# A change to a kernel

A Trainium2 kernel in raw Bass. Each change is traced through the code before it is run; then its result is given, and at the end why.

## The inputs

From the reference program:

~~~python
D_MODEL = 2048
BATCH = 1
SEQ = 256
DEPTH = 1
GRID_W = 64
NA_HEAD_DIM = 64
NA_WIDTH = D_MODEL // 2
NA_HEADS = NA_WIDTH // NA_HEAD_DIM
NA_WIN_ROWS = 8
NA_WIN_COLS = 16
HG_KEY_DIM = 128
HG_VAL_DIM = 128
HG_WIDTH = D_MODEL // 2
HG_HEADS = HG_WIDTH // HG_VAL_DIM
HG_KEY_WIDTH = HG_HEADS * HG_KEY_DIM
HG_CHUNK = 64
N_BRANCHES = 2
NORM_EPS = 1e-6
IN_COLS = 4 * NA_WIDTH + 3 * HG_KEY_WIDTH + 2 * HG_WIDTH + N_BRANCHES * D_MODEL
kernel_name = "hybrid_natten_hgrn2_gated_merge_encoder"
_drawn_inputs = setup_inputs
def setup_inputs(seed: int = 0) -> dict:
    key = jax.random.key(seed)
    ks = jax.random.split(key, 11)
    f32 = jnp.float32
    nrm = lambda k, s: jax.random.normal(k, s, f32)
    x = nrm(ks[0], (BATCH, SEQ, D_MODEL))
    norm_pre_w = 1.0 + 0.02 * nrm(ks[1], (DEPTH, D_MODEL))
    w_in = nrm(ks[2], (DEPTH, D_MODEL, IN_COLS)) * D_MODEL ** -0.5
    b_gate = 0.02 * nrm(ks[3], (DEPTH, N_BRANCHES * D_MODEL))
    na_rel_bias = 0.1 * nrm(ks[4], (DEPTH, NA_HEADS, 2 * NA_WIN_ROWS - 1, 2 * NA_WIN_COLS - 1))
    hg_lb_logits = 0.5 * nrm(ks[5], (DEPTH + 1, 2, HG_KEY_WIDTH))
    hg_norm_w = 1.0 + 0.02 * nrm(ks[6], (DEPTH, HG_WIDTH))
    w_branch = nrm(ks[7], (DEPTH, NA_WIDTH + HG_WIDTH, D_MODEL)) * NA_WIDTH ** -0.5
    w_out = nrm(ks[8], (DEPTH, D_MODEL, D_MODEL)) * D_MODEL ** -0.5
    norm_post_w = 1.0 + 0.02 * nrm(ks[9], (DEPTH, D_MODEL))
    return {"x": x, "norm_pre_w": norm_pre_w, "w_in": w_in, "b_gate": b_gate,
            "na_rel_bias": na_rel_bias, "hg_lb_logits": hg_lb_logits, "hg_norm_w": hg_norm_w,
            "w_branch": w_branch, "w_out": w_out, "norm_post_w": norm_post_w}
def setup_inputs(seed=0):
    import zlib
    import numpy as np
    out = dict(_drawn_inputs(seed))
    spreads = {}
    factors = {'b_gate': 8.0, 'na_rel_bias': 12.269, 'hg_norm_w': 11.446, 'norm_post_w': 11.275}
    for name, (base, spread) in spreads.items():
        noise = np.random.default_rng([zlib.crc32(name.encode()), seed]).standard_normal(out[name].shape)
        drawn = base * np.exp(spread * noise) if base else spread * noise
        out[name] = __import__('jax').numpy.asarray(drawn.astype(out[name].dtype))
    for name, factor in factors.items():
        out[name] = (out[name] * factor).astype(out[name].dtype)
    return out
~~~

## The kernel

This version passes the check below. Parts that the changes do not touch are left out, as marked.

~~~python
from contextlib import ExitStack
import concourse.bass as bass
from concourse import mybir
ALU = mybir.AluOpType
ACT = mybir.ActivationFunctionType
AX = mybir.AxisListType
F32 = mybir.dt.float32
F32R = mybir.dt.float32r
U32 = mybir.dt.uint32
P = 128
T = 256
D = 2048
KT = D // P
NG = 8
GRID_W = 64
ROWS = T // GRID_W
HEAD = 64
WIN_C = 16
BIAS_R, BIAS_C = 15, 31
HALF_W = GRID_W // 2
SPAN = 40
EDGE = SPAN - HALF_W
REACH = SPAN + EDGE
KEYS = ROWS * SPAN
BLANK = T - KEYS
EPS = 1e-6
NEG = -1e30
IN_SLOTS = 10
TAIL_GATES = (24, 25, 27, 28, 29, 30, 26, 31)
I_SLOTS = (30, 31)
TAIL = len(TAIL_GATES)
PRE_BLOCKS = 4
N_PRE = 4 * PRE_BLOCKS
M_IN = NG * IN_SLOTS + TAIL
N_IN = N_PRE + M_IN
N_BR = D // P
LAST_BLOCK = 3
RAW = 4
HALVES = 4
SHARED_BLOCKS = ((0, 2), (0, 3), (1, 2))
LEVELS = 8
EARLY_LEVELS, LATE_LEVELS = (0, 1, 2), (3, 4, 5, 6)
STRIP = 32
WARM_UP = 6
KEEP_WARM = 2
FIRST_K = 4
NSLOT_Q, NSLOT_K, NSLOT_Z, NSLOT_F, NSLOT_B, NSLOT_HQ, NSLOT_G0, NSLOT_G1, NSLOT_G2, NSLOT_HZ = range(10)
COL_TILE = {NSLOT_Q: 0, NSLOT_K: 8, NSLOT_Z: 24, NSLOT_F: 40, NSLOT_B: 48, NSLOT_HQ: 32, NSLOT_HZ: 64}
V_TILE, I_TILE, GATE_TILE = 16, 56, 72
V_HOME, I_HOME = 3, 5
class Steps:
    def __init__(self, sem, per_group):
        self.sem, self.per_group, self.base, self.k = sem, per_group, 0, 0
    def begin(self, g):
        self.base, self.k = g * self.per_group, 0
    def resume(self, g):
        self.base = g * self.per_group
    def done(self, instruction):
        instruction.then_inc(self.sem, 1)
        self.k += 1
    def settle(self, engine, but=0):
        engine.wait_ge(self.sem, self.base + (self.k - but))
    def end(self):
        assert self.k == self.per_group, (self.k, self.per_group)
def encoder_layer(nc, x, norm_pre_w, w_in, b_gate, na_rel_bias, hg_lb_logits, hg_norm_w, w_branch,
# ... lines 66 to 69 left out
    with ExitStack() as ctx:
        def sb(name, shape, dt=F32):
            return ctx.enter_context(nc.sbuf_tensor(name, shape, dt))
        def sem(name):
            return ctx.enter_context(nc.semaphore(name))
# ... lines 75 to 91 left out
        prob, prob_t = wide[:, 0:2, :], wide[:, 2:4, :]
# ... lines 93 to 97 left out
        scores_t = sb("scores_t", [P, 4 * P])
        block = sb("block", [P, 7, P])
        win = sb("win", [P, 2, SPAN])
        first_rows = bias_m[:, :, :, :].rearrange("p u a k -> p (u a k)")
# ... lines 102 to 120 left out
        psum = ctx.enter_context(nc.psum_tensor("psum", [P, 8, 512], F32))
        bank = [psum[:, i, :] for i in range(8)]
        ps_s, ps_pt, ps_o, ps_tr = bank[0:4]
        ps_proj, ps_lvl = bank[4:6], bank[6:8]
        ps_heads = (ps_s, ps_pt)
        near_slot = [ps_lvl[i // 2][:, (i % 2) * T:(i % 2 + 1) * T] for i in range(4)]
        def dec_of(level):
            if level in LATE_LEVELS:
                both = wide[:, level - LATE_LEVELS[0], :]
                return both[:, 0:T], both[:, T:2 * T]
            b = level if level in EARLY_LEVELS else 0
            return q_dec[:, b, :], k_dec[:, b, :]
        turn_bank = (None, *bank[1:4], bank[7], bank[0], bank[6], bank[1])
        first_turned = (bank[0], bank[6])
# ... lines 135 to 168 left out
        max_ready, exp_ready, prob_ready = sem("max_ready"), sem("exp_ready"), sem("prob_ready")
        pt_done, pt_taken = sem("pt_done"), sem("pt_taken")
        pv_done, nz_tanh = sem("pv_done"), sem("nz_tanh")
        oa_ready, oa_hi, oa_lo = sem("oa_ready"), sem("oa_hi"), sem("oa_lo")
# ... lines 173 to 185 left out
        scaled = sem("scaled")
        def wait(engine, semaphore, value):
            if isinstance(value, int) and value <= 0:
                return
            engine.wait_ge(semaphore, value)
        def grid_rows(ap, t):
            return ap[0].rearrange("(r u c) d -> u c r d", r=ROWS, u=2)[t]
        def store(engine, t, c):
            engine.dma_start(grid_rows(out, t)[:, :, c * 512:(c + 1) * 512],
                             o_tok[:, t, c * 512:(c + 1) * 512]).then_inc(out_stored, 16)
        def made(g, s):
            return g * IN_SLOTS + (s + 1)
        def raw_count(n4, r):
            return n4 * 16 + (16 if r > 1 else 0)
        def place(g, s):
            n = g * IN_SLOTS + (N_PRE + s)
            return n, n % RAW, raw_count(n // RAW, n % RAW)
        def early_place(n):
            return n, n % RAW, raw_count(n // RAW, n % RAW)
        def token_tiles(home, c, t):
            first = big[:, 12 * c + home, t * P:(t + 1) * P]
            return bass.AP(first.tensor, first.offset, [list(first.ap[0]), [3 * T, 4], [1, P]])
        def by_columns(ap):
            return ap.rearrange("p (c r) -> p r c", r=ROWS)
        def by_rows(ap):
            return ap.rearrange("p (r c) -> p r c", r=ROWS)
        def first_key(v):
            return BLANK * (1 - v)
        def prob_keys(a, v, k, n):
            start = KEYS * (1 - v) + k
            return prob_n[:, a, start:start + n]
        def at(ap, i):
            if isinstance(i, int):
                return ap[:, i]
            return ap[:, bass.ds(i, 1)].rearrange("p a b -> p (a b)")
        def block_columns(ap, c):
            return ap[:, 512 * c:512 * (c + 1)] if isinstance(c, int) else ap[:, bass.ds(c * 512, 512)]
        def column(ap, i):
            return ap[:, i:i + 1] if isinstance(i, int) else ap[:, bass.ds(i, 1)]
        def both_tiles(ap):
            return bass.AP(ap.tensor, ap.offset, [list(ap.ap[0]), [3 * P, 2], [1, P]])
        blk = ctx.enter_context(nc.Block())
        @blk.sync
        def _(sp):
            def load(r, src, n):
                wait(sp, lo_ready, n * 2 - 2 * RAW + 2)
                dst = raw[:, r, :]
                k = src.shape[1]
                sp.dma_start(dst.rearrange("p (k c) -> p k c", k=k), src).then_inc(raw_landed[r], 16)
            def load_bias(g):
                wait(sp, bias_ready, g * 4)
                for rq in range(ROWS):
                    for a in range(2):
                        src = bass.AP(na_rel_bias.tensor,
                                      (g * 2 + a) * (BIAS_R * BIAS_C) + (7 - rq) * BIAS_C + 15 - (REACH - 1 - EDGE),
                                      [[1, HALF_W], [BIAS_C, ROWS], [1, REACH]])
                        dst = bias_raw[ROWS - 1 - rq:P:ROWS, a * ROWS:(a + 1) * ROWS, :]
                        sp.dma_start(dst, src).then_inc(bias_landed, 16)
            def time_order(g):
                if g == 0:
                    sp.wait_ge(block_taken, 2 * PRE_BLOCKS)
                wait(sp, hg_out, g - 1)
                for u in range(2):
                    for r in range(ROWS):
                        src = big[r:P:ROWS, g * 3 + I_HOME, u * P:(u + 1) * P]
                        row = (r % 2) * GRID_W + u * HALF_W
                        dst = big[row:row + HALF_W, I_SLOTS[g % 2], (r // 2) * P:(r // 2 + 1) * P]
                        sp.dma_start(dst, src).then_inc(i_landed, 16)
            def group(g):
                for s in range(IN_SLOTS):
                    if s == 1:
                        load_bias(g)
                    if s == 4:
                        time_order(g)
                    col = g + COL_TILE[s] if s in COL_TILE else g * 3 + (GATE_TILE + s - NSLOT_G0)
                    n, r, _ = place(g, s)
                    load(r, w_in_v[:, :, col * P:col * P + P], n)
            def load_x(first_k, last_k, t, landed):
                cols = slice(first_k * P, last_k * P)
                sp.dma_start(x_tok[:, t, cols], grid_rows(x, t)[:, :, cols]).then_inc(landed, 16)
            def early(n):
                c, r = n // 4, n % 4
                col = (V_TILE if c < 2 else I_TILE) * P + (c % 2) * 512
                src = w_in_v[:, 4 * r:4 * r + 4, col:col + 512]
                load(r, src, n)
            def first_weights(k):
                sp.dma_start(raw[:, k // FIRST_K, 512 * (k % FIRST_K):512 * (k % FIRST_K + 1)],
                             w_in_v[:, k, V_TILE * P:V_TILE * P + 512]).then_inc(first_landed[k], 16)
# ... lines 274 to 297 left out
            for jj in range(0, N_BR // RAW):
                for r in range(RAW):
                    load(r, w_branch_v[:, :, bass.ds(jj * (RAW * P) + r * P, P)], jj * RAW + (N_IN + r))
            for c in range(0, 4):
                for r in range(4):
                    load(r, w_out_v[:, 4 * r:4 * r + 4, bass.ds(c * 512, 512)], c * RAW + (N_IN + N_BR + r))
            for i, (t, c) in enumerate(((0, 0), (0, 1), (1, 0), (1, 1), (1, 3))):
                sp.wait_ge(out_ready, i + 1)
# ... lines 306 to 308 left out
        def _(pool):
# ... lines 310 to 314 left out
            for i in range(7):
                n = 1 << i
                v = block[:, i, :].rearrange("p (b w) -> p b w", w=n)
                src = ones[:, :].rearrange("p (b w) -> p b w", w=n)
                nc.gpsimd.affine_select(out=v, in_=src, compare_op=ALU.is_ge, fill=0.0, base=0,
# ... lines 320 to 338 left out
            def mask_bias(g):
                pool.wait_ge(bias_landed, g * 128 + 128)
                wait(pool, s_taken, g * 2)
                for v in range(2):
                    w = win[:, v:v + 1, :].to_broadcast([P, ROWS, SPAN])
                    for a in range(2):
                        rows = bias_raw[:, a * ROWS:(a + 1) * ROWS, EDGE * v:EDGE * v + SPAN]
                        nc.gpsimd.tensor_tensor(by_columns(bias_m[:, v, a, :]), rows, w, ALU.add).then_inc(bias_ready, 1)
            pool.wait_ge(rows_ready, 1)
            def power(g):
                pool.wait_ge(ms_ready, g + 1)
                nc.gpsimd.tensor_tensor(hg_rst, hg_ms, neg_half.to_broadcast([P, 2]), ALU.pow).then_inc(rst_ready, 1)
# ... lines 351 to 355 left out
            def out_power(t):
                pool.wait_ge(msq2_ready, t + 1)
                nc.gpsimd.tensor_tensor(rstd[:, t:t + 1], msq[:, t:t + 1], neg_half, ALU.pow).then_inc(rstd2_ready, 1)
            def add_scaled(i):
                t, c = SHARED_BLOCKS[i]
                pool.wait_ge(scaled, i + 1)
                v = block_columns(o_tok[:, t, :], c)
                nc.gpsimd.tensor_tensor(v, v, block_columns(x_tok[:, t, :], c), ALU.add).then_inc(pool_out_ready, 1)
            out_power(0)
            add_scaled(0)
            out_power(1)
            add_scaled(1)
            add_scaled(2)
        @blk.scalar
        def _(act):
            def split_hi(n, r, landed, h):
                if isinstance(n, int) and n == 1:
                    for k in range(2):
                        act.wait_ge(first_landed[FIRST_K + 2 * h + k], 16)
                elif h == 0:
                    act.wait_ge(raw_landed[r], landed)
                wait(act, half_used, n * 2 + h - HALVES + 1)
                nc.scalar.activation(w_hi[:, (2 * r + h) % HALVES, :], raw[:, r, 1024 * h:1024 * (h + 1)],
                                     ACT.Copy).then_inc(hi_ready, 1)
            def split_tile(n, r, landed):
                split_hi(n, r, landed, 0)
                split_hi(n, r, landed, 1)
            def split_next(n, n4, r):
                r1, c1 = (r + 1) % RAW, n4 + (r + 1) // RAW
                split_tile(n + 1, r1, raw_count(c1, r1))
            def take_part(n, b):
                act.wait_ge(half_used, n * 2 + 2)
                nc.scalar.activation(part[:, b, :], ps_proj[b][:, T:2 * T], ACT.Copy).then_inc(part_ready, 1)
            def gate_tanh(i, g, s):
                act.wait_ge(tile_out, made(g, s))
                v = at(gates, i)
                nc.scalar.activation(v, v, ACT.Tanh, scale=0.5, bias=column(half_bg, i)).then_inc(gate_ready, 1)
            def tanh_half(v, g, s, semaphore):
                act.wait_ge(tile_out, made(g, s))
                nc.scalar.activation(v[0], v[1], ACT.Tanh, scale=0.5).then_inc(semaphore, 1)
            def exp_head(g, a):
                act.wait_ge(max_ready, g * 2 + a + 1)
                for u in range(2):
                    v = prob[:, a, u * T:u * T + KEYS]
                    i = 2 * a + u
                    nc.scalar.activation(v, v, ACT.Exp, bias=nmax[:, i:i + 1],
                                         accum_out=rsum[:, i:i + 1]).then_inc(exp_ready, 1)
            def take_prob_t(g, a):
                act.wait_ge(pt_done, g * 2 + a + 1)
                nc.scalar.activation(prob_t[:, a, BLANK:BLANK + 2 * KEYS], ps_pt[:, BLANK:BLANK + 2 * KEYS],
                                     ACT.Copy).then_inc(pt_taken, 1)
            def attention(g, s):
                if s == 2:
                    act.wait_ge(tile_out, made(g, NSLOT_K))
                    nc.scalar.activation(qk_hi, na[:, 0:2, :].rearrange("p a b -> p (a b)"),
                                         ACT.Copy).then_inc(qk_hi_ready, 1)
                if s == 3:
                    exp_head(g, 0)
                if s == 4:
                    tanh_half((na_th, na_z), g, NSLOT_Z, nz_tanh)
                    tanh_half((f_in, f_in), g, NSLOT_F, f_tanh)
                if s == 5:
                    tanh_half((suf_b, suf_b), g, NSLOT_B, b_tanh)
                    exp_head(g, 1)
                if s == 6:
                    take_prob_t(g, 0)
                if s == 7:
                    take_prob_t(g, 1)
                    gate_tanh(g * 3, g, NSLOT_G0)
                if s == 8:
                    gate_tanh(g * 3 + 1, g, NSLOT_G1)
                if s == 9:
                    gate_tanh(g * 3 + 2, g, NSLOT_G2)
            def out_square(g):
                act.wait_ge(hg_out, g + 1)
                for i in range(2):
                    nc.scalar.activation(o_sq[:, i * P:(i + 1) * P], ps_tr[:, i * P:(i + 1) * P], ACT.Square,
                                         accum_out=hg_ss[:, i:i + 1]).then_inc(ss_done, 1)
            def out_scale(g):
                act.wait_ge(rst_ready, g + 1)
                for i in range(2):
                    nc.scalar.activation(o_h[:, i * P:(i + 1) * P], ps_tr[:, i * P:(i + 1) * P], ACT.Copy,
                                         scale=hg_rst[:, i:i + 1]).then_inc(o_scaled, 1)
            def hgrn_hi(g):
                act.wait_ge(ob_ready, g + 1)
                nc.scalar.activation(at(branch_hl, g + NG)[:, 0:T], o_h, ACT.Copy).then_inc(ob_hi, 1)
            def previous(g, s):
                if s == 0:
                    tanh_half((hth, hz), g - 1, NSLOT_HZ, hz_tanh)
                    act.wait_ge(oa_ready, g)
                    nc.scalar.activation(at(branch_hl, g - 1)[:, 0:T], na_th, ACT.Copy).then_inc(oa_hi, 1)
                if s == 6:
                    out_square(g - 1)
                if s == 7:
                    out_scale(g - 1)
                if s == 9:
                    hgrn_hi(g - 1)
            def group(g, first):
                for s in range(IN_SLOTS):
                    split_tile(*place(g, s + 1))
                    if first and s == 0:
                        take_block(PRE_BLOCKS - 1)
                    if not first:
                        previous(g, s)
                    attention(g, s)
                    take_part(place(g, s)[0], s % 2)
            def first_split_hi(k):
                act.wait_ge(first_landed[k], 16)
                nc.scalar.activation(w_hi[:, k // 2, 512 * (k % 2):512 * (k % 2) + 512],
                                     raw[:, 0, 512 * k:512 * (k + 1)],
                                     ACT.Copy).then_inc(hi_ready if k % 2 else first_w_hi, 1)
            def first_hi(t):
                act.wait_ge(xt_done, t + 1)
                for k in range(2):
                    nc.scalar.activation(x_hl[:, k, t * P:(t + 1) * P], first_turned[t][:, k * P:(k + 1) * P], ACT.Copy,
                                         scale=norm_w[:, k:k + 1]).then_inc(xhi_ready, 1)
            def x_hi(k):
                act.wait_ge(xt_done, k // 2 + 2)
                nc.scalar.activation(x_hl[:, k, 0:T], turn_bank[k // 2][:, (k % 2) * T:(k % 2 + 1) * T], ACT.Copy,
                                     scale=norm_w[:, k:k + 1]).then_inc(xhi_ready, 1)
            def square(side):
                wait(act, ss_ready, 2 * side)
                for t in range(2):
                    if side == 0:
                        act.wait_ge(x_first_landed[t], 16)
                    act.wait_ge(x_landed[side][t], 16)
                    nc.scalar.activation(squares[t], x_tok[:, t, side * (D // 2):(side + 1) * (D // 2)], ACT.Square,
                                         accum_out=ssq[:, 2 * side + t:2 * side + t + 1]).then_inc(ss_ready, 1)
            def take_block(c):
                act.wait_ge(half_used, 8 * (c + 1))
                if c == 0:
                    act.wait_ge(rstd_ready, 1)
                for t in range(2):
                    src = bank[4 + 2 * (c % 2) + t].rearrange("p (g c) -> p g c", g=4)
                    nc.scalar.activation(token_tiles(V_HOME if c < 2 else I_HOME, c % 2, t), src, ACT.Copy,
                                         scale=rstd[:, t:t + 1]).then_inc(block_taken, 1)
            def act_hi(i):
                act.wait_ge(xs_ready, i + 1)
                nc.scalar.activation(act_hl[:, 2 * i:2 * i + 2, 0:T], x_pair[i % 2], ACT.Copy).then_inc(act_hi_ready, 1)
            rows = ((0, hg_lb_logits.rearrange("l d (h c) -> (l d h) c", c=P)),
                    (32, b_gate.rearrange("o (h c) -> (o h) c", c=P)),
# ... lines 497 to 500 left out
            act.wait_ge(norm_turned, 1)
            nc.scalar.activation(norm_w, ps_norm, ACT.Copy).then_inc(norm_ready, 1)
            act.wait_ge(norm_ready, 1)
            for t in range(2):
# ... lines 505 to 514 left out
            act.wait_ge(vec_turned, 1)
            nc.scalar.activation(vec[:, 0:72], ps_vec, ACT.Copy).then_inc(vec_ready, 1)
            square(0)
            for h in range(2):
# ... lines 519 to 544 left out
            def take_branch(n, b, j):
                act.wait_ge(half_used, n * 2 + 1)
                wait(act, y_sum, j)
                nc.scalar.activation(part[:, 0, :], ps_proj[b][:, T:2 * T], ACT.Copy).then_inc(part_ready, 1)
                act.wait_ge(half_used, n * 2 + 2)
                nc.scalar.activation(part[:, 1, :], ps_lvl[b][:, T:2 * T], ACT.Copy).then_inc(part_ready, 1)
            def split_y(j, b):
                act.wait_ge(y_sum, j + 1)
                nc.scalar.activation(at(act_hl, j)[:, 0:T], y_sums[b], ACT.Copy,
                                     scale=0.5).then_inc(y_hi, 1)
# ... lines 555 to 571 left out
            def block_square(c, t, early=0):
                act.wait_ge(half_used, c * (2 * RAW) + (2 * (N_IN + N_BR + RAW) - early))
                nc.scalar.activation(hg[:, 2 * t:2 * t + 2, :].rearrange("p a b -> p (a b)"), at(psum, c * 2 + t),
                                     ACT.Square, accum_out=column(ssq, c + 4 * t)).then_inc(block_sq, 1)
# ... lines 576 to 583 left out
            def scale(i):
                t, c = SHARED_BLOCKS[i]
                act.wait_ge(rstd2_ready, t + 1)
                nc.scalar.activation(block_columns(o_tok[:, t, :], c), bank[c * 2 + t], ACT.Copy,
                                     scale=rstd[:, t:t + 1]).then_inc(scaled, 1)
# ... lines 589 to 599 left out
        def _(dve):
            take_s = Steps(take_step, LEVELS - 2)
            na_s, hg_s, ob_s = Steps(na_step, 3), Steps(hg_step, 2 * 2 + 1 + 2 * (LEVELS - 1)), Steps(ob_step, 1)
            def split_lo(n, r, h):
                dve.wait_ge(hi_ready, n * 2 + h + 1)
                i = (2 * r + h) % HALVES
                nc.vector.tensor_tensor(w_lo[:, i, :], raw[:, r, 1024 * h:1024 * (h + 1)],
                                        w_hi[:, i, :].bitcast(F32), ALU.subtract).then_inc(lo_ready, 1)
            def split_tile(n, r):
                split_lo(n, r, 0)
                split_lo(n, r, 1)
            def split_next(n, r):
                split_tile(n + 1, (r + 1) % RAW)
            def take_tile(g, s, dst):
                b = s % 2
                dve.wait_ge(part_ready, made(g, s))
                src, prt = ps_proj[b][:, 0:T], part[:, b, :]
                if dst is na_q:
                    dst = na_q[:, ::-1]
                elif dst is f_in or dst is suf_b or dst is hq:
                    dst, src, prt = by_rows(dst), by_columns(src), by_columns(prt)
                nc.vector.tensor_tensor(dst, src, prt, ALU.add).then_inc(tile_out, 1)
            def scores_and_max(g, a, near=False):
# ... lines 623 to 626 left out
                if a == 0:
                    dve.wait_ge(bias_ready, g * 4 + 4)
                def live(ap):
                    return ap.rearrange("p (u k) -> p u k", u=2)[:, :, 0:KEYS]
                pv = live(prob[:, a, :])
# ... lines 632 to 659 left out
            def gate_constants(v, keep, key, semaphore, g, direction):
                dve.wait_ge(semaphore, g + 1)
                i = g + 8 * direction
                hg_s.done(nc.vector.tensor_scalar(key, v, column(half_shut, i), column(half_open, i),
                                                  ALU.mult, ALU.add))
                hg_s.done(nc.vector.tensor_scalar(keep, v, column(half_open, i), column(mid, i), ALU.mult, ALU.add))
            def sides(left, right, half, left_at=0, right_at=None, spread=1):
                start = left.offset + left_at
                step = right.offset + (half if right_at is None else right_at) - start
                return bass.AP(left.tensor, start, [list(left.ap[0]), [2 * half, T // (2 * half)], [step, 2], [spread, half]])
            def grow(half, taken=None):
                if taken is not None:
                    take_s.settle(dve)
                hg_s.done(nc.vector.tensor_tensor(sides(suf_f, pre_b, half), sides(suf_f, pre_b, half),
                                                  sides(pre_f, suf_b, half, 2 * half - 1, 0, 0), ALU.mult))
                if taken is not None:
                    take_near(taken)
                hg_s.settle(dve)
                hg_s.done(nc.vector.tensor_tensor(sides(suf_b, pre_f, half), sides(suf_b, pre_f, half),
                                                  sides(suf_b, pre_f, half, half, half - 1, 0), ALU.mult))
            def decayed(g, level, taken=None):
                half = 1 << level
                hg_s.settle(dve)
                if level > 0:
                    dve.wait_ge(dec_ready, g * 8 + level)
                    grow(half // 2, taken)
                    hg_s.settle(dve)
                q_out, k_out = dec_of(level)
                nc.vector.tensor_tensor(sides(q_out, q_out, half), sides(hq, hq, half), sides(suf_b, pre_f, half), ALU.mult)
                nc.vector.tensor_tensor(sides(k_out, k_out, half), sides(key_f, key_b, half),
                                        sides(suf_f, pre_b, half), ALU.mult).then_inc(dec_ready, 1)
            def take_nearest(g):
                take_s.begin(g)
                dve.wait_ge(lvl_done, g * 3 + 1)
                take_s.done(nc.vector.tensor_copy(both_tiles(scores_t[:, :]),
                                                  near_slot[1].rearrange("p (a t) -> p a t", a=2)))
# ... lines 696 to 707 left out
            def last_near():
                dve.wait_ge(lvl_done, NG * 3 - 1)
                dve.wait_ge(lvl_taken, NG * 3 - 2)
                for level in LATE_LEVELS:
                    nc.vector.memset(small[:, 120:121], 0.0)
                    take_near(level)
                    if level != LATE_LEVELS[-1]:
                        take_s.settle(dve)
                take_s.end()
            def take_far(g):
                dve.wait_ge(lvl_done, g * 3 + 3)
                nc.vector.tensor_copy(scores_t[:, P:3 * P], ps_tr[:, 0:T]).then_inc(lvl_taken, 1)
            def attention(g, s, first=False):
                if s == 2:
                    dve.wait_ge(qk_hi_ready, g + 1)
                    nc.vector.tensor_tensor(qk_lo, na[:, 0:2, :].rearrange("p a b -> p (a b)"), qk_hi.bitcast(F32),
                                            ALU.subtract).then_inc(qk_lo_ready, 1)
                if s == 3:
                    na_s.begin(g)
                    wait(dve, lvl_done, g * 3 - 1)
                    scores_and_max(g, 0, not first)
                if s == 4:
                    normalise(g, 0, not first)
                    if not first:
                        take_far(g - 1)
                if s == 5:
                    scores_and_max(g, 1)
                    hg_s.begin(g)
                    gate_constants(f_in, pre_f, key_f, f_tanh, g, 0)
                if s == 6:
                    normalise(g, 1)
                    gate_constants(suf_b, suf_b, key_b, b_tanh, g, 1)
                    nc.vector.memset(suf_f, 1.0)
                    nc.vector.memset(pre_b, 1.0)
                    hg_s.settle(dve)
                    hg_s.done(nc.vector.tensor_tensor(key_s, key_f, key_b, ALU.add))
                    dve.wait_ge(tile_out, made(g, NSLOT_HQ))
                    decayed(g, 0)
                if s == 7:
                    decayed(g, 1)
                if s == 8:
                    decayed(g, 2)
                if s == 9:
                    take_nearest(g)
                    dve.wait_ge(nz_tanh, g + 1)
                    take_s.settle(dve)
                    na_s.done(nc.vector.scalar_tensor_tensor(out=na_th, in0=na_th, scalar=1.0, in1=na_z,
                                                             op0=ALU.add, op1=ALU.mult))
                    take_near(0)
                    dve.wait_ge(pv_done, g + 1)
                    take_s.settle(dve)
                    na_s.settle(dve)
                    nc.vector.scalar_tensor_tensor(out=na_th, in0=na_th, scalar=0.5, in1=ps_o[:, 0:T][:, ::-1], op0=ALU.mult,
                                                   op1=ALU.mult).then_inc(oa_ready, 1)
                    take_near(1)
            def attention_lo(g):
                dve.wait_ge(oa_hi, g + 1)
                nc.vector.tensor_tensor(at(branch_hl, g)[:, T:2 * T], na_th,
                                        at(branch_hl, g)[:, 0:T].bitcast(F32), ALU.subtract).then_inc(oa_lo, 1)
            def mean_square(g):
                dve.wait_ge(ss_done, g * 2 + 2)
                nc.vector.tensor_scalar(hg_ms, hg_ss, 1.0 / P, EPS, ALU.mult, ALU.add).then_inc(ms_ready, 1)
            def hgrn_out(g):
                ob_s.begin(g)
                dve.wait_ge(hz_tanh, g + 1)
                ob_s.done(nc.vector.scalar_tensor_tensor(out=hth, in0=hth, scalar=1.0, in1=hz, op0=ALU.add,
                                                         op1=ALU.mult))
                ob_s.settle(dve)
                ob_s.end()
                dve.wait_ge(o_turned, g + 1)
                nc.vector.scalar_tensor_tensor(out=o_h, in0=ps_tr[:, T:2 * T], scalar=column(half_hgw, g), in1=hth,
                                               op0=ALU.mult, op1=ALU.mult).then_inc(ob_ready, 1)
            def hgrn_lo(g):
                dve.wait_ge(ob_hi, g + 1)
                nc.vector.tensor_tensor(at(branch_hl, g + NG)[:, T:2 * T], o_h,
                                        at(branch_hl, g + NG)[:, 0:T].bitcast(F32), ALU.subtract).then_inc(ob_lo, 1)
            def previous(g, s):
                if s == 0:
                    hg_s.resume(g - 1)
                    dve.wait_ge(pt_done, g * 2)
                    take_s.resume(g - 1)
                    decayed(g - 1, 3, 2)
# ... lines 790 to 802 left out
            def link(ins):
                nonlocal links
                ins.then_inc(setup_step, 1)
                links += 1
                dve.wait_ge(setup_step, links)
# ... lines 808 to 822 left out
            def level_masks():
                dve.wait_ge(const_step, 3 + 14)
                for level in range(1, 7):
                    same = block[:, level, :]
                    if level < 6:
                        ins = nc.vector.tensor_tensor(same, block[:, level + 1, :], same, ALU.subtract)
                    else:
                        ins = nc.vector.tensor_scalar(same, same, -1.0, 1.0, ALU.mult, ALU.add)
                    ins.then_inc(masks_ready, 1)
            tile_dst = {NSLOT_Q: na_q, NSLOT_K: na_k, NSLOT_Z: na_z, NSLOT_F: f_in, NSLOT_B: suf_b, NSLOT_HQ: hq,
                        NSLOT_HZ: hz}
            def group(g, first):
                for s in range(IN_SLOTS):
                    split_tile(*place(g, s + 1)[0:2])
                    if not first:
                        previous(g, s)
                    attention(g, s, first)
                    if s == 6 and not first:
                        mean_square(g - 1)
                    take_tile(g, s, tile_dst[s] if s in tile_dst else at(gates, g * 3 + (s - NSLOT_G0)))
            def first_lo(t):
                dve.wait_ge(xhi_ready, 2 * t + 2)
                for k in range(2):
                    nc.vector.scalar_tensor_tensor(out=x_hl[:, k, T + t * P:T + (t + 1) * P],
                                                   in0=first_turned[t][:, k * P:(k + 1) * P],
                                                   scalar=norm_w[:, k:k + 1],
                                                   in1=x_hl[:, k, t * P:(t + 1) * P].bitcast(F32),
                                                   op0=ALU.mult, op1=ALU.subtract).then_inc(xn_ready, 1)
            def x_lo(k):
                dve.wait_ge(xhi_ready, k - k % 2 + 4)
                nc.vector.scalar_tensor_tensor(out=x_hl[:, k, T:2 * T],
                                               in0=turn_bank[k // 2][:, (k % 2) * T:(k % 2 + 1) * T],
                                               scalar=norm_w[:, k:k + 1], in1=x_hl[:, k, 0:T].bitcast(F32),
                                               op0=ALU.mult, op1=ALU.subtract).then_inc(xn_ready, 1)
            def rstd_set_up():
                dve.wait_ge(ss_ready, 4)
                link(nc.vector.tensor_tensor(ssum, ssq[:, 0:2], ssq[:, 2:4], ALU.add))
                nc.vector.tensor_scalar(msq, ssum, 1.0 / D, EPS, ALU.mult, ALU.add).then_inc(msq_ready, 1)
            def make_turner():
                dve.wait_ge(rstd_ready, 1)
                dve.wait_ge(const_step, 5)
                for t in range(2):
                    nc.vector.tensor_scalar(turner[:, t, :], block[:, 0, :], rstd[:, t:t + 1], None,
                                            ALU.mult).then_inc(turner_ready, 1)
            def scale_pair(i):
                v = x_pair[i % 2]
                rows = rstd_rows[:, 0:T]
                rows = bass.AP(rows.tensor, rows.offset, [list(rows.ap[0]), [0, 2], [1, T]])
                nc.vector.tensor_tensor(v, x_hl[:, 2 * i:2 * i + 2, 0:T].bitcast(F32),
                                        x_hl[:, 2 * i:2 * i + 2, T:2 * T].bitcast(F32), ALU.add).then_inc(xs_step, 1)
                dve.wait_ge(xs_step, i + 1)
                nc.vector.tensor_tensor(v, v, rows, ALU.mult).then_inc(xs_ready, 1)
            def act_lo(i):
                dve.wait_ge(act_hi_ready, i + 1)
                nc.vector.tensor_tensor(act_hl[:, 2 * i:2 * i + 2, T:2 * T], x_pair[i % 2],
                                        act_hl[:, 2 * i:2 * i + 2, 0:T].bitcast(F32), ALU.subtract).then_inc(act_ready, 1)
            def first_split_lo(k):
                dve.wait_ge(hi_ready if k % 2 else first_w_hi, k // 2 + 1)
                half = slice(512 * (k % 2), 512 * (k % 2) + 512)
                nc.vector.tensor_tensor(w_lo[:, k // 2, half], raw[:, 0, 512 * k:512 * (k + 1)],
                                        w_hi[:, k // 2, half].bitcast(F32),
                                        ALU.subtract).then_inc(lo_ready if k % 2 else first_w_lo, 1)
# ... lines 885 to 931 left out
            def merge(b, j):
                ya, yb = hz, hth
                for i, (y, ps) in enumerate(((ya, ps_proj[b]), (yb, ps_lvl[b]))):
                    dve.wait_ge(part_ready, j * 2 + (M_IN + i + 1))
                    nc.vector.tensor_tensor(y, ps[:, 0:T], part[:, i, :], ALU.add).then_inc(y_step, 1)
                for i, y in enumerate((ya, yb)):
                    dve.wait_ge(y_step, j * 4 + i + 1)
                    nc.vector.scalar_tensor_tensor(out=y, in0=at(gates, j + N_BR * i), scalar=1.0, in1=y,
                                                   op0=ALU.add, op1=ALU.mult).then_inc(y_step, 1)
                dve.wait_ge(y_step, j * 4 + 4)
                nc.vector.tensor_tensor(y_sums[b], ya, yb, ALU.add).then_inc(y_sum, 1)
            def split_y(j, b):
                dve.wait_ge(y_hi, j + 1)
                nc.vector.scalar_tensor_tensor(out=at(act_hl, j)[:, T:2 * T], in0=y_sums[b], scalar=0.5,
                                               in1=at(act_hl, j)[:, 0:T].bitcast(F32), op0=ALU.mult,
                                               op1=ALU.subtract).then_inc(y_ready, 1)
# ... lines 948 to 958 left out
            def weigh(c, t):
                dve.wait_ge(block_sq, c * 2 + t + 1)
                nc.vector.tensor_tensor(at(psum, c * 2 + t), at(psum, c * 2 + t),
                                        block_columns(post_w, c), ALU.mult).then_inc(out_taken, 1)
# ... lines 963 to 970 left out
            def out_mean_square(t):
                dve.wait_ge(block_sq, 2 * LAST_BLOCK + t + 1)
                nc.vector.tensor_reduce(ssum[:, t:t + 1], ssq[:, 4 * t:4 * t + 4], AX.X, ALU.add).then_inc(fin_step, 1)
                dve.wait_ge(fin_step, t + 1)
                nc.vector.tensor_scalar(msq[:, t:t + 1], ssum[:, t:t + 1], 1.0 / D, EPS, ALU.mult,
                                        ALU.add).then_inc(msq2_ready, 1)
            def add_residual(t, c):
                nc.vector.scalar_tensor_tensor(out=block_columns(o_tok[:, t, :], c), in0=bank[c * 2 + t],
                                               scalar=rstd[:, t:t + 1],
                                               in1=block_columns(x_tok[:, t, :], c), op0=ALU.mult,
                                               op1=ALU.add).then_inc(out_ready, 1)
# ... lines 982 to 990 left out
            for c in (0, 1, 3):
                if c == 3:
                    dve.wait_ge(out_taken, 8)
                add_residual(1, c)
        @blk.tensor
        def _(pe):
            def project(n, r, sums, operand, between):
                def half(h):
                    return (2 * r + h) % HALVES, [(8 * h + kk, slice(kk * P, (kk + 1) * P)) for kk in range(8)]
                whole = sums[0] is sums[1]
                for h in range(2):
# ... lines 1002 to 1005 left out
                    for k, w in blocks:
                        nc.tensor.matmul(sums[h][:, :], w_hi[:, i, w], operand[:, k, :], start=k == 0 if whole else k % 8 == 0,
                                         stop=False, skip_group_check=True)
                if whole:
                    between()
                for h in range(2):
                    pe.wait_ge(lo_ready, n * 2 + h + 1)
                    i, blocks = half(h)
                    for k, w in blocks:
                        ins = nc.tensor.matmul(sums[h][:, 0:T], w_lo[:, i, w], operand[:, k, 0:T], start=False,
                                               stop=k == KT - 1 if whole else k % 8 == 7, skip_group_check=True)
                    ins.then_inc(half_used, 1)
            def turned(k, t):
                if k < 2:
                    return first_turned[t][:, k * P:(k + 1) * P]
                c = (k % 2) * T + t * P
                return turn_bank[k // 2][:, c:c + P]
            def turn_x(first_k, last_k, t, landed):
                pe.wait_ge(landed, 16)
                for k in range(first_k, last_k):
                    ins = nc.tensor.transpose(turned(k, t), x_tok[:, t, k * P:(k + 1) * P], block[:, 0, :])
                    if k == 1 or (t == 1 and k % 2 == 1):
                        ins.then_inc(xt_done, 1)
            def warm(count):
                for _ in range(count):
                    nc.tensor.matmul(ps_proj[1][:, 0:P], ones[:, :], ones[:, :], start=True, stop=True)
            def first_products(k, t):
                hi, lo = x_hl[:, k, t * P:(t + 1) * P], x_hl[:, k, T + t * P:T + (t + 1) * P]
                w = slice((k % 2) * 512, (k % 2 + 1) * 512)
                pe.wait_ge(hi_ready if k % 2 else first_w_hi, k // 2 + 1)
                pe.wait_ge(xn_ready, 2 * t + 2 if k < 2 else k + 3)
                nc.tensor.matmul(bank[4 + t], hi, w_hi[:, k // 2, w], start=(k == 0), stop=False)
                nc.tensor.matmul(bank[4 + t], lo, w_hi[:, k // 2, w], start=False, stop=False)
                pe.wait_ge(lo_ready if k % 2 else first_w_lo, k // 2 + 1)
                return nc.tensor.matmul(bank[4 + t], hi, w_lo[:, k // 2, w], start=False, stop=False)
            def first_tile():
                turn_x(0, FIRST_K, 0, x_first_landed[0])
# ... lines 1043 to 1054 left out
            def early_tile(n):
                c, r = n // 4, n % 4
                for h in range(2):
# ... lines 1058 to 1061 left out
                    if (n, h) == (5, 1):
                        pe.wait_ge(turner_ready, 2)
                        for t in range(2):
                            ins = nc.tensor.matmul(rstd_rows[:, t * P:(t + 1) * P], ones[:, :], turner[:, t, :],
                                                   start=True, stop=True)
                        ins.then_inc(rows_ready, 1)
                    if c == 0:
                        pe.wait_ge(xn_ready, 4 * r + 2 * h + 4)
                    elif c > 1 and r == 0 and h == 0:
                        pe.wait_ge(block_taken, 2 * (c - 1))
                    pe.wait_ge(lo_ready, n * 2 + h + 1)
                    i = (2 * r + h) % HALVES
                    for t in range(2):
                        sums = bank[4 + 2 * (c % 2) + t]
                        for kk in range(2):
                            k = 4 * r + 2 * h + kk
                            w = slice(kk * 512, (kk + 1) * 512)
                            hi, lo = x_hl[:, k, t * P:(t + 1) * P], x_hl[:, k, T + t * P:T + (t + 1) * P]
                            nc.tensor.matmul(sums, hi, w_hi[:, i, w], start=(k == 0), stop=False)
                            nc.tensor.matmul(sums, hi, w_lo[:, i, w], start=False, stop=False)
                            ins = nc.tensor.matmul(sums, lo, w_hi[:, i, w], start=False, stop=(k == KT - 1))
                    ins.then_inc(half_used, 1)
            def both_scores(g):
                pe.wait_ge(qk_lo_ready, g + 1)
                wait(pe, s_taken, g * 2)
                wait(pe, pt_taken, g * 2)
                for u in range(2):
                    q, k = slice(u * P, (u + 1) * P), slice(T + first_key(u), T + first_key(u) + KEYS)
                    for i, (left, right) in enumerate(((qk_hi, qk_hi), (qk_hi, qk_lo), (qk_lo, qk_hi))):
                        for a in range(2):
                            rows = slice(HEAD * a, HEAD * (a + 1))
                            ins = nc.tensor.matmul(ps_heads[a][:, u * T:u * T + KEYS], left[rows, q], right[rows, k],
                                                   start=(i == 0), stop=(i == 2))
                            if (u, i) == (1, 2):
                                ins.then_inc(s_done, 1)
            def turn_prob(g, a):
                pe.wait_ge(prob_ready, g * 2 + a + 1)
                if a == 0:
                    pe.wait_ge(s_taken, g * 2 + 2)
                wait(pe, pt_taken, g * 2 + a)
                for kt in range(2):
                    for u in range(2):
                        ins = nc.tensor.transpose(ps_pt[:, kt * T + u * P:kt * T + (u + 1) * P],
                                                  prob_keys(a, u, kt * P, P), block[:, 0, :])
                ins.then_inc(pt_done, 1)
            def heads_out(g):
                pe.wait_ge(pt_taken, g * 2 + 2)
                v_now = big[:, g * 3 + V_HOME, :]
                if g == 0:
                    pe.wait_ge(block_taken, 2 * PRE_BLOCKS)
                wait(pe, oa_ready, g)
                for kt in range(2):
                    seen, start = first_key(kt), kt * T + first_key(kt)
                    for c in range(0, P, STRIP):
                        ins = nc.tensor.matmul(ps_o[c:c + STRIP, seen:seen + KEYS],
                                               v_now[:, kt * P + c:kt * P + c + STRIP],
                                               prob_t[:, c // HEAD, start:start + KEYS], start=(kt == 0), stop=(kt == 1),
                                               skip_group_check=True)
                ins.then_inc(pv_done, 1)
            def near_scores(dst, keys, queries, level):
                width = max(STRIP, 1 << level)
                for s0 in range(0, T, STRIP):
                    t0 = s0 - s0 % width
                    if (1 << level) >= STRIP:
                        t0 ^= width
                    row = s0 % P
                    ins = nc.tensor.matmul(dst[row:row + STRIP, t0:t0 + width], keys[:, s0:s0 + STRIP],
                                           queries[:, t0:t0 + width], start=True, stop=True)
                return ins
            def near_session(g, levels):
                early = levels is EARLY_LEVELS
                pe.wait_ge(dec_ready, g * 8 + levels[-1] + 1)
                if early:
                    wait(pe, lvl_taken, g * 3 - 1)
                    near_scores(near_slot[0], key_s, hq, 0)
                else:
                    pe.wait_ge(lvl_taken, g * 3 + 1)
                for i, level in enumerate(levels):
                    q, k = dec_of(level)
                    ins = near_scores(near_slot[i + early], k, q, level)
                ins.then_inc(lvl_done, 1)
            def far_scores(g):
                pe.wait_ge(dec_ready, g * 8 + LEVELS)
                wait(pe, ob_ready, g)
                q, k = dec_of(LEVELS - 1)
                for i in range(2):
                    j = 1 - i
                    ins = nc.tensor.matmul(ps_tr[:, i * P:(i + 1) * P], k[:, i * P:(i + 1) * P],
                                           q[:, j * P:(j + 1) * P], start=True, stop=True)
                ins.then_inc(lvl_done, 1)
            def hgrn_sum(g):
                pe.wait_ge(lvl_taken, g * 3 + 3)
                pe.wait_ge(i_landed, (g + 1) * 2 * ROWS * 16)
                i_now = big[:, I_SLOTS[g % 2], :]
                wait(pe, ob_ready, g)
                for t in range(2):
                    for i in range(2):
                        ins = nc.tensor.matmul(ps_tr[:, t * P:(t + 1) * P],
                                               scores_t[:, i * T + t * P:i * T + (t + 1) * P],
                                               i_now[:, i * P:(i + 1) * P], start=(i == 0), stop=(i == 1))
                ins.then_inc(hg_out, 1)
            def turn_out(g):
                pe.wait_ge(o_scaled, g * 2 + 2)
                for i in range(2):
                    c = slice(i * P, (i + 1) * P)
                    ins = nc.tensor.matmul(by_columns(ps_tr[:, T:2 * T])[:, 2 * i:2 * i + 2, :], o_h[:, c],
                                           block[:, 0, :].rearrange("p (r c) -> p r c", r=2), start=True, stop=True,
                                           is_transpose=True)
                ins.then_inc(o_turned, 1)
            def attention(g, s):
                if s == 2:
                    both_scores(g)
                if s == 5:
                    turn_prob(g, 0)
                if s == 6:
                    turn_prob(g, 1)
                if s == 8:
                    heads_out(g)
                    near_session(g, EARLY_LEVELS)
            def previous(g, s):
                if s == 2:
                    near_session(g - 1, LATE_LEVELS)
                    far_scores(g - 1)
                if s == 5:
                    hgrn_sum(g - 1)
                if s == 7:
                    turn_out(g - 1)
            def group(g, first):
                for s in range(IN_SLOTS):
                    n, r, _ = place(g, s)
                    wait(pe, tile_out, made(g, s - 2))
                    def between():
                        if s == 0:
                            if not first:
                                attention(g - 1, IN_SLOTS - 1)
                        else:
                            attention(g, s - 1)
                            if not first:
                                previous(g, s - 1)
                    project(n, r, [ps_proj[s % 2]] * 2, act_hl, between)
# ... lines 1202 to 1204 left out
            pe.wait_ge(norm_landed, 16)
            nc.tensor.transpose(ps_norm, norm_rows[:, :], block[0:KT, 0, 0:KT]).then_inc(norm_turned, 1)
            warm(1)
            first_tile()
            pe.wait_ge(vec_landed, 3 * 16)
            nc.tensor.transpose(ps_vec, vec_rows[:, :], block[0:72, 0, 0:72]).then_inc(vec_turned, 1)
            for n in range(1, N_PRE):
                early_tile(n)
# ... lines 1213 to 1222 left out
            def branch(n, r, j):
                if isinstance(j, int) and j < 2:
                    pe.wait_ge(tile_out, M_IN - 1 + j)
                else:
                    pe.wait_ge(y_sum, j - 1)
                project(n, r, [ps_proj[r % 2], ps_lvl[r % 2]], branch_hl, lambda: pe.wait_ge(ob_lo, NG))
# ... lines 1229 to 1234 left out
            def out_sums(c, t, r, h):
                for kk in range(2):
                    k = 4 * r + 2 * h + kk
                    w, i = slice(kk * 512, (kk + 1) * 512), (2 * r + h) % HALVES
                    hi, lo = act_hl[:, k, t * P:(t + 1) * P], act_hl[:, k, T + t * P:T + (t + 1) * P]
                    o = at(psum, c * 2 + t)
                    nc.tensor.matmul(o, hi, w_hi[:, i, w], start=(k == 0), stop=False)
                    nc.tensor.matmul(o, hi, w_lo[:, i, w], start=False, stop=False)
                    ins = nc.tensor.matmul(o, lo, w_hi[:, i, w], start=False, stop=(k == KT - 1))
                return ins
            def column_block(c):
                for r in range(RAW):
                    for h in range(2):
                        pe.wait_ge(lo_ready, c * (2 * RAW) + (2 * (N_IN + N_BR + r) + h + 1))
                        pe.wait_ge(y_ready, 4 * r + 2 * h + 2)
                        if not (c is LAST_BLOCK and r == RAW - 1):
                            for t in range(2):
                                ins = out_sums(c, t, r, h)
                            ins.then_inc(half_used, 1)
# ... lines 1254 to 1260 left out
_INS = ["x", "norm_pre_w", "w_in", "b_gate", "na_rel_bias", "hg_lb_logits", "hg_norm_w", "w_branch", "w_out",
        "norm_post_w"]
def kernel(**inputs):
# ... lines 1264 to 1268 left out
    for name in _INS:
        a = _np.ascontiguousarray(inputs[name])
        arrays[f"in_{name}"] = a
        args.append(nc.dram_tensor(f"in_{name}", a.shape, mybir.dt.from_np(a.dtype), kind="ExternalInput").ap())
    out = nc.dram_tensor("out_0", (1, T, D), F32, kind="ExternalOutput").ap()
# ... lines 1274 to 1277 left out
~~~

## The check

Each version is built for the chip and then run in the instruction-level simulator with its race detector on. The run must end, and the outputs must be finite and agree with the reference within bounds. A version can fail by a data race, a semaphore race, a deadlock, NaN or inf, wrong values, a read of memory that it has not written, or a refusal by the build. The simulator fills memory that was never written with NaN and refuses most reads of bytes that still belong to an earlier tile. The race detector takes semaphore waits and drains, with what follows from them, as order. Queue order serves between TensorE's matmuls and transposes, except in the row-tile case below; on another engine it does not order a compute instruction's write after an earlier compute instruction's read, whatever the distance. It also counts as data races, when nothing orders them, two engines on one PSUM bank and 32-partition quadrant, reads included; two matmuls from different row tiles of one tiling mode into one bank and quadrant; and two Pool instructions in which different Q7 cores both read or both write the same 16 partitions, the cores being counted from each operand's start partition. A wait on an engine's compute instruction covers its earlier compute instructions. Most reads of SBUF or PSUM bytes last written under another tensor's name are refused, padding included.

## Change 1, to the kernel above

~~~diff
--- before.py
+++ after.py
@@ -1099,10 +1099,15 @@
                 if a == 0:
                     pe.wait_ge(s_taken, g * 2 + 2)
                 wait(pe, pt_taken, g * 2 + a)
-                for kt in range(2):
-                    for u in range(2):
-                        ins = nc.tensor.transpose(ps_pt[:, kt * T + u * P:kt * T + (u + 1) * P],
-                                                  prob_keys(a, u, kt * P, P), block[:, 0, :])
+                for u in range(2):
+                    kt = 1 - u
+                    nc.tensor.transpose(ps_pt[:, kt * T + u * P:kt * T + (u + 1) * P], prob_keys(a, u, kt * P, P),
+                                        block[:, 0, :])
+                for u in range(2):
+                    edge = slice(BLANK * (1 - u), BLANK * (1 - u) + P - BLANK)
+                    first = u * (T + P) + edge.start
+                    ins = nc.tensor.transpose(ps_pt[:, first:first + P - BLANK], prob_keys(a, u, u * P, P)[edge, :],
+                                              block[edge, 0, edge])
                 ins.then_inc(pt_done, 1)
             def heads_out(g):
                 pe.wait_ge(pt_taken, g * 2 + 2)
~~~

### Trace

1. The diff has one hunk, in `turn_prob` on the tensor queue.
   - Removed: four transposes over `kt`, `u` in {0,1}, each 128 by 128, into `ps_pt` (bank 1).
   - Added, first loop: two full transposes with `kt = 1 - u`, source `prob_keys`, identity `block[:, 0, :]`.
   - Added, second loop: two transposes of a row slice `edge` of `prob_keys(a, u, u * P, P)`, identity `block[edge, 0, edge]`, into 32 columns of `ps_pt`.
   - The increment `ins.then_inc(pt_done, 1)` stays on the last instruction. The waits on `prob_ready`, `s_taken` and `pt_taken` stay.

2. Constants: SPAN = 40, ROWS = 4, so KEYS = 160 and BLANK = 96. P - BLANK = 32.
   - First loop, u=0: kt=1, output columns 256..383, source start 160+128 = 288, so 288..415 of `prob_n`.
   - First loop, u=1: kt=0, output columns 128..255, source start 0, so 0..127.
   - Second loop, u=0: edge = 96..127, first = 0 + 96, so output columns 96..127. Source is 160..287, rows 96..127.
   - Second loop, u=1: edge = 0..31, first = 384 + 0, so output columns 384..415. Source is 128..255, rows 0..31.

3. Question: does the reader take columns that are no longer written? `take_prob_t` reads `ps_pt[:, BLANK:BLANK + 2 * KEYS]`, which is 96..415. The writes cover 96..127, 128..255, 256..383 and 384..415, on all 128 partitions. The union is exactly 96..415. The dropped columns 0..95 and 416..511 are not in that read. `heads_out` reads `prob_t[:, c // HEAD, start:start + KEYS]`, with start 96 for kt=0 (96..255) and 256 for kt=1 (256..415). Both lie in the copied range, so coverage is complete.

4. Question: are the edge values the right ones? The old layout puts query q of half u against key tile kt at column kt*256 + u*128 + q. For kt=u=0, queries 96..127 go to columns 96..127. For kt=u=1, queries 0..31 go to 384..415. In `prob_n` the partitions are queries, so slicing rows by `edge` picks just those queries while all 128 keys of the tile remain as free columns. The identity slices `block[96:128, 0, 96:128]` and `block[0:32, 0, 0:32]` are diagonal blocks, each a 32 by 32 identity. Each value lands where the old code put it. The source bytes are subsets of the old reads, blanks included, so no new unwritten read arises.

5. Question: are the operands legal? For the edges, the source is [32, 128], the identity is [32, 32] and the output is [128, 32]. The form with a smaller identity is already used in `nc.tensor.transpose(ps_vec, vec_rows[:, :], block[0:72, 0, 0:72])`. Source and identity start at the same partition, 96 or 0. The Trainium skill's TensorE page allows row positions 0, 32, 64 and 96, taken from where the SBUF operands start. The output starts at partition 0 and stays in one 2 KiB bank. Elements are 4 bytes wide, so the pairing trouble of narrow transposes does not arise.

6. Question: does the count of `pt_done` survive? There is one increment per call and two calls per group, as before. `take_prob_t` waits for g*2 + a + 1: 1 and 2 for g=0, 7 and 8 for g=3, 15 and 16 for g=7. No count moved, and no deadlock follows.

7. Question: do writers on other engines meet bank 1? `wait(pe, pt_taken, g * 2 + a)` holds a=1 behind the scalar engine's copy of a=0. For a=0, `pe.wait_ge(s_taken, g * 2 + 2)` holds the transposes behind the release of both score banks. The changed transposes sit after these waits, so the cross-engine order is what it was.

8. Question: does queue order cover the four transposes among themselves? The old four contract over partitions 0..127, one row tile covering the whole array. The two edge transposes contract over 32 partitions each.
   - Edge u=0: SBUF operands at partitions 96..127, row tile 96, stationary width 128, output on partitions 0..127 of bank 1.
   - Edge u=1: SBUF operands at partitions 0..31, row tile 0, stationary width 128, output on partitions 0..127 of bank 1.

   Both have the tile size 32 rows by 128 columns, one tiling mode. The row tiles differ. The bank is the same, and all four quadrants coincide. The columns 96..127 and 384..415 are disjoint, but the conflict goes by bank and quadrant, not address.

9. Test against anything between them: the loop body holds only `nc.tensor.transpose(...)`, and no `pe.wait_ge` or increment stands between u=0 and u=1. The only increment follows the second one. The check states that queue order serves between TensorE instructions except across row tiles. The Trainium skill's PSUM page likewise says that different row tiles must not access one bank at the same time, that software has to synchronise them, and that such writes raise the collision error. No line closes this.

10. Comparison with the passing code for the same hazard: `both_scores` uses `rows = slice(HEAD * a, HEAD * (a + 1))`, row tiles 0 and 64, but writes `ps_heads[a]`, bank 0 for a=0 and bank 1 for a=1. Its different row tiles go to different banks. `near_scores` and `heads_out` contract over all 128 partitions and split only the output partitions, which are column tiles. So the edge pair introduces a case these lines do not have.

11. Neighbours of the pair: the full transposes before it are of another tiling mode, so the stated rule does not name them with the edges. The next call's edges are separated from this call's by the `pt_taken` wait, which follows `pt_done` and the copy. The finding is therefore the pair inside each call, met first at g=0, a=0 and repeated in all 16 calls.

12. Weighing: values, coverage, shapes, counts and cross-engine order all hold. The remaining fault is that row tile 96 and row tile 0 of one mode write bank 1, quadrants 0 to 3, back to back with nothing ordering them. It is present on every schedule. The forecast is a data race reported on `ps_pt` in the first `turn_prob`; the small doubt is whether the detector treats this transpose pair as concurrent tiles.

Verdict before the run: it fails with a data race (chance of passing: 8 in 100).

### Result

The version failed with a data race.

~~~text
PsumBankConflict: PSUM bank conflict (core 0): PE WRITE(psum) and the earlier PE WRITE(psum) both use PSUM bank 1, partitions 0-31, and nothing orders them: the earlier instruction is PE instruction #652 and engine PE is only synchronized with PE instructions through #601. PSUM collision: two Tensor Engine matmuls from different row tiles (stationary operands at SBUF partitions 96 and 0, tiling mode 32x128) write the same PSUM bank quadrant (partitions 0-127 and 0-127) without ordering. The PE array runs different row tiles of one tiling mode concurrently; on trn2 this is NRT error 1004 (PSUM_COLLISION) at 4 or more fp32 columns per matmul and silently wrong sums at 1-2 columns.
Prior Instruction I-4865 :  PE Matmult out=[dt.float32@psum_set+608:[[4096, 128], [1, 32]]] in=[dt.float32@block_set+86112:[[896, 32], [1, 32]], dt.float32@prob_n_set+80032:[[832, 32], [1, 128]]] start_tensor_calc=True stop_tensor_calc=True is_transpose=True tile_size=(32, 128) tile_position=(96, 0) 
Current Instruction I-4866 :  PE Matmult out=[dt.float32@psum_set+896:[[4096, 128], [1, 32]]] in=[dt.float32@block_set:[[896, 32], [1, 32]], dt.float32@prob_n_set+128:[[832, 32], [1, 128]]] start_tensor_calc=True stop_tensor_calc=True is_transpose=True tile_size=(32, 128) tile_position=(0, 0)  update:S[pt_done]++1
~~~

## Trying a fix

Steps 8 and 9 found this fault: I-4865 at tile_position (96, 0) and I-4866 at (0, 0), both in mode 32x128, are the `u` = 0 and `u` = 1 edge transposes into bank 1. The second must wait for the first's completion; both narrow transposes can stay.

~~~diff
--- before.py
+++ after.py
@@ -169,4 +169,5 @@
         max_ready, exp_ready, prob_ready = sem("max_ready"), sem("exp_ready"), sem("prob_ready")
         pt_done, pt_taken = sem("pt_done"), sem("pt_taken")
+        edge_turned = sem("edge_turned")
         pv_done, nz_tanh = sem("pv_done"), sem("nz_tanh")
         oa_ready, oa_hi, oa_lo = sem("oa_ready"), sem("oa_hi"), sem("oa_lo")
@@ -1107,6 +1108,10 @@
                     edge = slice(BLANK * (1 - u), BLANK * (1 - u) + P - BLANK)
                     first = u * (T + P) + edge.start
+                    if u == 1:
+                        pe.wait_ge(edge_turned, g * 2 + a + 1)
                     ins = nc.tensor.transpose(ps_pt[:, first:first + P - BLANK], prob_keys(a, u, u * P, P)[edge, :],
                                               block[edge, 0, edge])
+                    if u == 0:
+                        ins.then_inc(edge_turned, 1)
                 ins.then_inc(pt_done, 1)
             def heads_out(g):
~~~

The wait puts row tile 0 after the completion of row tile 96. Calls run in the order `g * 2 + a`, one increment each, so the value is reached; the next increment follows this wait on the same queue. `pt_done` keeps its counts, and `pt_taken` separates the edges of successive calls. What remains is one more semaphore against an unprinted total, and a value or later race that the first error hid. Both look unlikely. Chance of passing: 90 in 100.

The patched version passed the check.

The run confirms that one same-engine wait inside each call satisfies the race detector and that values and counts survive; the patched version was not run on a chip. This cures the fault, and the wait orders no more than the conflicting pair needs, plus what follows it in the queue. It gives up the overlap of the two edges.

## Why change 1 failed

The deciding rule, that queue order does not serve across row tiles of one mode in one bank and quadrant, is in the check and on the PSUM page of the Trainium skill. Before the change each transpose spanned 128 rows, one row tile, so queue order was enough. A chip would be harmed: the page measures error 1004 at 4 or more fp32 columns, and each edge writes 32; this kernel was not run on one.

The trace in hindsight. The forecast was right, and steps 8 and 9 decided it; both hold. Step 7's claim that `s_taken` releases both score banks rests on left-out lines. The result settles step 12's doubt: the detector does treat transposes as matmuls in row tiles. The failing version stopped at the conflict, so its coverage and values were not run to the end; the patched version keeps the same four transposes and passed, which bears out steps 3 and 4.

To carry over. When a transpose or matmul is cut to fewer contraction rows, work out the row tile of each piece from its SBUF start partition, and check that two pieces in different row tiles of one tiling mode never write one PSUM bank and quadrant with nothing but queue order between them.
